# A change to a kernel

A Trainium2 kernel in Tile. Each change is traced through the code before it is run; then its result is given, and at the end why.

## The inputs

From the reference program:

~~~python
D_MODEL = 1024
BATCH = 1
SEQ = 256
DEPTH = 1
MIX_WIDTH = D_MODEL
MLA_WIDTH = MIX_WIDTH // 2
RET_WIDTH = MIX_WIDTH - MLA_WIDTH
MLA_HEADS = 4
MLA_NOPE_DIM = 128
MLA_ROPE_DIM = 64
MLA_QK_DIM = MLA_NOPE_DIM + MLA_ROPE_DIM
MLA_V_DIM = MLA_WIDTH // MLA_HEADS
MLA_Q_RANK = 256
MLA_KV_RANK = 128
Q_BLOCK = 128
RET_HEADS = 4
RET_HEAD_DIM = RET_WIDTH // RET_HEADS
RET_CHUNK = 128
MEM_TOKENS = 256
CROSS_HEADS = 4
CROSS_HEAD_DIM = D_MODEL // CROSS_HEADS
N_GROUPS = 4
EXPERTS_PER_GROUP = 8
N_EXPERTS = N_GROUPS * EXPERTS_PER_GROUP
TOP_K = 2
EXPERT_FF = 256
ROPE_BASE = 10000.0
EPS = 1e-6
NEG_INF = -1e30
IN_SPLITS = (MLA_Q_RANK, MLA_KV_RANK, MLA_ROPE_DIM, RET_WIDTH, RET_WIDTH, RET_WIDTH, RET_WIDTH)
IN_COLS = sum(IN_SPLITS)
DEPTH_2 = 2
HEAD_DIM = 64
FOX_HEADS = 8
FOX_WIDTH = FOX_HEADS * HEAD_DIM
POOL_GROUPS = 4
POOL_WINDOWS = (2, 4, 8, 16)
POOL_WIDTH = D_MODEL - FOX_WIDTH
POOL_GROUP_DIM = POOL_WIDTH // POOL_GROUPS
RWKV_HEADS = D_MODEL // HEAD_DIM
def setup_inputs(seed=0):
    out = dict(first_inputs(seed))
    for name, value in second_inputs(seed + 1).items():
        if name != "x":
            out[name + "_2"] = value
    return out
def setup_inputs(seed=0):
    import zlib
    import numpy as np
    out = dict(_drawn_inputs(seed))
    spreads = {}
    factors = {'mla_q_norm_g': 7.082,
     'mla_kv_norm_g': 8.0,
     'mla_q_qk_g': 8.0,
     'mla_k_qk_g': 8.0,
     'ret_gn_g': 13.815,
     'cross_norm_g': 8.0,
     'mem_norm_g': 4.01,
     'cross_q_qk_g': 4.271,
     'cross_k_qk_g': 4.673,
     'hy_f_bias_2': 21.808,
     'hy_q_gain_2': 118.944,
     'hy_k_gain_2': 123.4,
     'rw_k_k_2': 200.0,
     'rw_ln_b_2': 200.0,
     'moe_norm_g': 8.0,
     'router_b_group': 8.0,
     'router_b_expert': 8.0,
     'ffn_norm_2': 3.246,
     'hy_pool_scale_2': 33.063,
     'rw_w0_2': 3.654,
     'rw_w1_2': 8.0,
     'rw_w2_2': 8.0,
     'rw_a0_2': 2.776,
     'rw_a1_2': 3.354,
     'rw_a2_2': 3.321,
     'rw_k_a_2': 20.662,
     'rw_r_k_2': 2.979,
     'rw_ln_w_2': 44.842}
    for name, (base, spread) in spreads.items():
        noise = np.random.default_rng([zlib.crc32(name.encode()), seed]).standard_normal(out[name].shape)
        drawn = base * np.exp(spread * noise) if base else spread * noise
        out[name] = __import__('jax').numpy.asarray(drawn.astype(out[name].dtype))
    for name, factor in factors.items():
        out[name] = (out[name] * factor).astype(out[name].dtype)
    return out
~~~

## The kernel

This version passes the check below. Parts that the changes do not touch are left out, as marked.

~~~python
import math
from contextlib import ExitStack
from itertools import chain
import numpy as np
import concourse.bass as bass
import concourse.tile as tile
from concourse import mybir
F32 = mybir.dt.float32
F32R = mybir.dt.float32r
I32 = mybir.dt.int32
AF = mybir.ActivationFunctionType
ALU = mybir.AluOpType
AX = mybir.AxisListType
PSUM = bass.MemoryType.PSUM
P = 128
# ... lines 16 to 40 left out
    tt = np.arange(T)
# ... lines 42 to 81 left out
def pack(inp):
    r = {"cols": np.concatenate([np.asarray(inp[n]).reshape(-1, P).T for n, _ in COLS], axis=1)}
# ... lines 84 to 92 left out
    def __init__(self, b, nk, tag, bufs, pool=None):
# ... lines 94 to 111 left out
class Block:
    def __init__(self, ctx, tc, I, C, out, dbg=None, phases="ABCDEFG"):
        self.ctx, self.tc, self.nc, self.I, self.C, self.out = ctx, tc, tc.nc, I, C, out
# ... lines 115 to 117 left out
        self.wp = e(tc.tile_pool(name="wp", bufs=1))
# ... lines 119 to 153 left out
        elif "B" in phases:
            with self.right("pS") as self.sp:
# ... lines 156 to 174 left out
    def nm(self, s="t"):
        self.n += 1
        return f"{s}_{self.n}"
    def t(self, shape, tag, bufs=1, dt=F32):
# ... lines 179 to 181 left out
        return self.pp.tile([P, 512], F32, tag="s2", bufs=self.n2, name=self.nm("s2"))[:p, :n]
    def s4(self, n, p=P):
        return self.pp.tile([P, 1024], F32, tag="s4", bufs=self.n4, name=self.nm("s4"))[:p, :n]
    def psa(self, w=512):
        return self.pa.tile([P, 512], F32, tag="acc", name=self.nm("acc"))[:, :w]
    def psb(self, w=512, p=P):
        return self.pb.tile([P, 512], F32, tag="ps", name=self.nm("ps"))[:p, :w]
# ... lines 189 to 194 left out
    def mm(self, out, lhsT, rhs, start, stop):
        return self.nc.tensor.matmul(out, lhsT, rhs, start=start, stop=stop, skip_group_check=True)
# ... lines 197 to 203 left out
    def act(self, out, in_, func=AF.Copy, **kw):
        self.nc.scalar.activation(out, in_, func, **kw)
    def tt(self, out, a, b, op):
        self.nc.vector.tensor_tensor(out, a, b, op)
# ... lines 208 to 214 left out
    def rstd(self, ssq, scale, eps, bufs=2):
        n = ssq.shape[1]
        v = self.t([P, 16], "rs_v", 4)[:, :n]
        self.ts(v, ssq, scale, eps, ALU.mult, ALU.add)
# ... lines 219 to 276 left out
    def lin_tm(self, *a):
        for _ in self.lin_tm_g(*a):
# ... lines 279 to 281 left out
    def fill(self, n):
        for _ in range(n):
# ... lines 284 to 299 left out
        at = 0
# ... lines 301 to 310 left out
    def to_fm(self, src, nk, f, t, k0=0):
        for b in range(0, nk, 4):
# ... lines 313 to 316 left out
            pv = ps.rearrange("p (k c) -> p k c", k=m)
            self.split_to(*f.blk(k0 + b, m, t * P, (t + 1) * P), pv)
# ... lines 319 to 347 left out
    def ssq_heads(self, src, H, W):
# ... lines 349 to 351 left out
        self.nc.vector.tensor_reduce(ss, sq, AX.X, ALU.add)
        return ss
    def rope_tables(self):
# ... lines 355 to 367 left out
        self.ts(kk, kk, magic, op0=ALU.add)
# ... lines 369 to 372 left out
        for c in (c1, c2, c3):
            self.stt(ang, kk, -c, ang, ALU.mult, ALU.add)
# ... lines 375 to 381 left out
        self.ts(cos, cos, -2.0, 1.0, ALU.mult, ALU.add)
        self.sin, self.cos = sin, cos
    def rope(self, out, x, t, half, H, off):
        c = self.cos[:, t, off : off + half].unsqueeze(1).broadcast_to([P, H, half])
        s = self.sin[:, t, off : off + half].unsqueeze(1).broadcast_to([P, H, half])
# ... lines 387 to 394 left out
        self.tt(out[:, :, half:], o[:, :, half:], m[:, :, half:], ALU.add)
    def softmax(self, ps, n, H, scale, diag=None):
        if diag is None:
            src = ps
        else:
# ... lines 400 to 402 left out
            cb = self.k["causal"].unsqueeze(1).broadcast_to([P, H, P])
            self.tt(s[:, :, diag:], ps[:, :, diag:], cb, ALU.add)
            src = s
        mx = self.t([P, 8], "mx", 4)[:, :H]
        self.nc.vector.tensor_reduce(mx, src, AX.X, ALU.max)
# ... lines 408 to 418 left out
    def phase_a(self, x, with_memory):
        nc, I = self.nc, self.I
# ... lines 421 to 426 left out
        W = I["w_in"][0]
# ... lines 428 to 479 left out
    def lin_res(self, f, w, x, after=None, ts=(0, 1)):
        y = x
        def res(c):
            def go(t, ps):
                self.tt(y[:, t, c * 512 : (c + 1) * 512], ps, x[:, t, c * 512 : (c + 1) * 512], ALU.add)
# ... lines 485 to 490 left out
    def mla(self, cb, fc, gq, gk):
        nc, I = self.nc, self.I
# ... lines 493 to 499 left out
        for t in range(2):
# ... lines 501 to 505 left out
            pr = self.t([P, 1, 64], "prp", 2)
            self.rope(pr, pg.unsqueeze(1), t, 32, 1, 0)
            prs.append(pr)
            sps.append(sp)
        todo = []
        def put(dst, src, w, t, h0, H):
            ts_ = slice(t * P, (t + 1) * P)
# ... lines 513 to 533 left out
        def kv_evac(h0):
            def go(t, ps):
# ... lines 536 to 539 left out
                self.ts(ssk2, ssk, sps[t], op0=ALU.add)
# ... lines 541 to 565 left out
        def scores(t, h0):
            n = P * (t + 1)
            pv = self.psb(2 * n).rearrange("p (h n) -> p h n", h=2)
            qs = slice(t * P, (t + 1) * P)
            for j in range(2):
                h = h0 + 2 * j
                r = slice(h % 2 * 64, h % 2 * 64 + 64)
                self.mm(pv[:, j, :], qTn[:, h, qs], kTn[:, h, :n], True, False)
                self.mm(pv[:, j, :], qTr[r, h // 2, qs], kTr[r, h // 2, :n], False, True)
            return self.softmax(pv, n, 2, scale, t * P)
        def turn(p, t, h0):
            qs = slice(t * P, (t + 1) * P)
# ... lines 578 to 594 left out
    def units(self, scores, turn, us, n, after=None):
# ... lines 596 to 639 left out
    def head_norm(self, dst, gain, c, todo):
        def go(t, ps):
            pv = ps.rearrange("p (h w) -> p h w", h=2)
            r = self.rstd(self.ssq_heads(pv, 2, 256), 1.0 / 256, EPS)
            n = self.t([P, 512], "rr", 4)
            for h in range(2):
                self.stt(n[:, h * 256 : (h + 1) * 256], pv[:, h, :], r[:, h : h + 1], gain)
# ... lines 647 to 655 left out
    def memory(self):
        nc, I = self.nc, self.I
# ... lines 658 to 664 left out
        W = I["cross_w_kv"][0]
        todo = []
        box = {}
        class Lazy:
            def k(_, *a):
# ... lines 670 to 676 left out
    def phase_b(self, x):
        nc, I = self.nc, self.I
# ... lines 679 to 689 left out
        def scores(t, h0):
            qs = slice(t * P, (t + 1) * P)
            pv = self.psb(512).rearrange("p (h n) -> p h n", h=2)
            for j in range(2):
                for k in range(2):
                    self.mm(pv[:, j, :], qT[:, 2 * (h0 + j) + k, qs], self.ckT[:, 2 * (h0 + j) + k, :], k == 0, k == 1)
            return self.softmax(pv, T, 2, 256.0 ** -0.5)
        def turn(p, t, h0):
            qs = slice(t * P, (t + 1) * P)
# ... lines 699 to 716 left out
    def cross_out(self, o, x, after=None):
# ... lines 718 to 736 left out
    def phase_c(self, x, o):
        nc, I = self.nc, self.I
# ... lines 739 to 753 left out
        def half(c):
            sl = slice(c * 512, c * 512 + 512)
            for t in range(2):
                self.act(self.junk()[:, :512], x[:, t, sl], AF.Square, accum_out=ss[:, t, c : c + 1])
            for t in range(2):
# ... lines 759 to 761 left out
                pv = ps.rearrange("p (k c) -> p k c", k=4)
                if t:
                    nc.vector.tensor_copy(xT[t][:, 4 * c : 4 * c + 4, :], pv)
                else:
                    self.act(xT[t][:, 4 * c : 4 * c + 4, :], pv)
                for k in range(4 * c, 4 * c + 4):
                    self.mm(pl[:, t, :], xT[t][:, k, :], wr[:, k, :], k == 0 and t == 0, k == 7)
            if c == 0:
                for t in range(2):
                    nc.gpsimd.tensor_tensor(hm[t][:, sl], x[:, t, sl], gb[:, sl], ALU.mult)
# ... lines 772 to 775 left out
        else:
            with self.right("pS") as self.sp:
# ... lines 778 to 785 left out
        self.tt(s2, ss[:, :, 0], ss[:, :, 1], ALU.add)
# ... lines 787 to 789 left out
        for t in range(2):
            nc.gpsimd.tensor_tensor(hm[t], hm[t], r[:, t : t + 1].broadcast_to([P, D]), ALU.mult)
        lg = self.pp.tile([P, 2, 36], F32, name="lg")
        self.tt(lg, pl, r.unsqueeze(2).broadcast_to([P, 2, 36]), ALU.mult)
        route = self.route(lg, bb, iota)
        A = next(route)
        pp = self.psb(64).rearrange("p (t e) -> p t e", t=2)
# ... lines 797 to 800 left out
        self.ts(pos, A, -1e6, 1e6, ALU.mult, ALU.add)
        self.tt(pos, pos, pp, ALU.add)
        def slots(g):
            m = self.t([P, 2, 4, 32], "Pm", 2)
            es = slice(4 * g, 4 * g + 4)
            for t in range(2):
                self.tt(m[:, t], pos[:, t, es].unsqueeze(2).broadcast_to([P, 4, 32]), iota[:, :32].unsqueeze(1).broadcast_to([P, 4, 32]), ALU.is_equal)
# ... lines 808 to 811 left out
        self.ts(over, pp, 32.0, op0=ALU.is_ge)
        self.tt(over, over, G, ALU.mult)
        acc = [self.psa(512) for _ in range(4)]
        for g in range(8):
            if g == 4:
# ... lines 817 to 821 left out
                nc.vector.tensor_reduce(mx, cnt, AX.X, ALU.max)
# ... lines 823 to 827 left out
            es = slice(4 * g, 4 * g + 4)
            PG = self.t([P, 2, 4, 32], "PG", 2)
            for t in range(2):
                self.tt(PG[:, t], Pm[:, t], G[:, t, es].unsqueeze(2).broadcast_to([P, 4, 32]), ALU.mult)
# ... lines 832 to 871 left out
        for t in range(2):
            for n in range(2):
                sl = slice(n * 512, (n + 1) * 512)
                self.tt(x[:, t, sl], acc[2 * t + n], x[:, t, sl], ALU.add)
# ... lines 876 to 881 left out
    def overflow(self, x, hm, over):
        nc = self.nc
        W = self.I["experts"].rearrange("(g n h) p c -> g n h p c", n=12, h=2)
        ov = over.rearrange("p t (g e) -> p t g e", e=4)
        hT = [self.t([P, 8, P], "xs", 2) for _ in range(2)]
# ... lines 887 to 892 left out
        with self.tc.For_i(0, 8) as g:
            gd = bass.ds(g, 1)
            for e in range(4):
# ... lines 896 to 899 left out
                for b in range(2):
                    c0 = e % 2 * 512 + b * P
                    w = [self.t([P, D], "y", 2).rearrange("p (k f) -> p k f", k=8) for _ in range(2)]
                    for u in range(2):
                        nc.sync.dma_start(w[u], W[gd, 0:8, e // 2, :, c0 + 256 * u : c0 + 256 * u + P].rearrange("g n p f -> p (g n) f"))
                    pg, pu = self.psb(T), self.psb(T)
                    for ps, wt in zip((pg, pu), w):
# ... lines 907 to 910 left out
                    self.tt(h[:, b, :], h[:, b, :], pu, ALU.mult)
                for n in range(2):
# ... lines 913 to 915 left out
                    sl = slice(n * 512, (n + 1) * 512)
                    for t in range(2):
# ... lines 918 to 920 left out
                        self.stt(x[:, t, sl], ps, col[:, t : t + 1], x[:, t, sl], ALU.mult, ALU.add)
    def route(self, lg, bb, iota):
# ... lines 923 to 925 left out
        b2 = lambda ap, n: ap.unsqueeze(2).broadcast_to([P, 2, n])
        by4 = lambda ap: ap.rearrange("p t (g e) -> p t g e", g=4)
        of4 = lambda ap: ap.unsqueeze(3).broadcast_to([P, 2, 4, 8])
        def first_max(v, n, off, nm_):
            mx, oh = tl(nm_ + "m", 2), tl(nm_ + "o", 2, n)
            red(mx, v, AX.X, ALU.max)
            self.tt(oh, v, b2(mx, n), ALU.is_equal)
            self.tt(oh, oh, iota[:, off : off + n].unsqueeze(1).broadcast_to([P, 2, n]), ALU.mult)
            red(mx, oh, AX.X, ALU.max)
            self.tt(oh, oh, b2(mx, n), ALU.is_equal)
            return oh
        def softmax(v, n, nm_):
            mx, e, sm = tl(nm_ + "x", 2), tl(nm_ + "e", 2, n), tl(nm_ + "s", 2)
            red(mx, v, AX.X, ALU.max)
            self.tt(e, v, b2(mx, n), ALU.subtract)
            self.act(e, e, AF.Exp)
            red(sm, e, AX.X, ALU.add)
# ... lines 943 to 947 left out
        self.tt(gbi, gl, bb[:, :4].unsqueeze(1).broadcast_to([P, 2, 4]), ALU.add)
        gs = first_max(gbi, 4, 32, "gm")
        out = tl("gout", 2, 4)
        self.ts(out, gs, -NEG, NEG, ALU.mult, ALU.add)
        lm, sb = tl("lm", 2, 32), tl("sb", 2, 32)
        self.tt(by4(lm), by4(el), of4(out), ALU.add)
        self.tt(sb, lm, bb[:, 4:].unsqueeze(1).broadcast_to([P, 2, 32]), ALU.add)
        o1 = first_max(sb, 32, 36, "t1")
        self.stt(sb, o1, 2 * NEG, sb, ALU.mult, ALU.add)
        o2 = first_max(sb, 32, 36, "t2")
        A, G = tl("A", 2, 32), tl("G", 2, 32)
        self.tt(A, o1, o2, ALU.add)
# ... lines 960 to 963 left out
        red(gw, gp, AX.X, ALU.add)
# ... lines 965 to 967 left out
        red(sm, G, AX.X, ALU.add)
# ... lines 969 to 982 left out
    def lin_fm(self, *a):
        for _ in self.lin_fm_g(*a):
# ... lines 985 to 995 left out
    def phase_d(self, x):
        nc, I = self.nc, self.I
        I = {k[:-2]: v for k, v in I.items() if k.endswith("_2")}
# ... lines 999 to 1013 left out
        W = I["hy_w_in"][0]
# ... lines 1015 to 1017 left out
        def head_evac(dst, g):
            def go(t, ps):
                pv = ps.rearrange("p (h w) -> p h w", h=8)
                r = self.rstd(self.ssq_heads(pv, 8, 64), 1.0 / 64, EPS)
                n = self.t([P, 512], "hn", 4)
                nv = n.rearrange("p (h w) -> p h w", h=8)
                self.tt(nv, pv, r.unsqueeze(2).broadcast_to([P, 8, 64]), ALU.mult)
                self.tt(nv, nv, g.unsqueeze(1).broadcast_to([P, 8, 64]), ALU.mult)
# ... lines 1026 to 1028 left out
        def f_evac(t, ps):
            z = self.t([P, 8], "fz", 2)
            self.tt(z, ps, fb, ALU.add)
# ... lines 1032 to 1066 left out
        def scores(t, h0, par):
            n, H = P * (t + 1), 4 // (t + 1)
            qs = slice(t * P, (t + 1) * P)
            pv = self.psb(H * n).rearrange("p (h n) -> p h n", h=H)
            r = slice(64 * par, 64 * par + 64)
            for j in range(H):
                h = h0 + 2 * j + par
                self.mm(pv[:, j, :], qT[r, h // 2, qs], kT[r, h // 2, :n], True, False)
                self.mm(pv[:, j, :], sel[:, h * P : (h + 1) * P], nct[:, :n], False, True)
            return self.softmax(pv, n, H, 1.0, t * P)
        def turn(p, t, h0, par):
            H = 4 // (t + 1)
            hs = slice(h0 + par, h0 + 2 * H, 2)
# ... lines 1080 to 1100 left out
        for h0 in range(0, 8, 4):
            po = self.psb(512)
            for h in range(h0, h0 + 4):
                r = slice(h % 2 * 64, h % 2 * 64 + 64)
# ... lines 1105 to 1112 left out
    def phase_f(self, x):
        nc = self.nc
        I = {k[3:-2]: v[0] for k, v in self.I.items() if k.startswith("rw_")}
# ... lines 1116 to 1130 left out
        for b in range(4):
# ... lines 1132 to 1137 left out
            s = slice(2 * b, 2 * b + 2)
            self.tt(dF[:, s, 1:], hF[:, s, : T - 1], hF[:, s, 1:], ALU.subtract)
            self.ts(dF[:, s, 0:1], hF[:, s, 0:1], -1.0)
        def mix(i):
            f = self.new_f()
            for b in range(0, 8, 2):
                xm = self.s2(512).rearrange("p (k c) -> p k c", k=2)
                for k in range(2):
                    c = i * 8 + b + k
                    self.stt(xm[:, k, :], dF[:, b + k, :], mu[:, c : c + 1], hF[:, b + k, :], ALU.mult, ALU.add)
                self.split_to(*f.blk(b, 2), xm)
            return f
        def rows(ap, n, extra=None):
# ... lines 1151 to 1153 left out
            if extra is not None:
                nc.sync.dma_start(r[n : n + 1], extra.unsqueeze(0))
# ... lines 1156 to 1214 left out
        for t in range(2):
            for i in range(0, 8, 2):
# ... lines 1217 to 1219 left out
                pv = pc.rearrange("p (b c j) -> p b c j", b=2, c=2)
                for d, sc in ((ep, 1.0), (em, -1.0)):
                    self.act(d[:, i : i + 2, 2 * t : 2 * t + 2, :], pv, AF.Exp, scale=sc)
        Dc = self.pp.tile([P, 8, 3], F32, name="Dc")
        self.tt(Dc, ep[:, :, 0:3, 64], em[:, :, 1:4, 0], ALU.mult)
# ... lines 1225 to 1228 left out
        arx = lambda x_, sl: ar[:, sl, :, x_, :].rearrange("p i c t -> p (i c) t")
        for j in range(4):
            sl = slice(2 * j, 2 * j + 2)
            self.tt(arx(1, sl), arx(1, sl), fl(ep[:, sl, :, 1:65]), ALU.mult)
        v0 = k4("v0")
        UV = [None, None, k4("UV", "uv", 2), k4("UV", "uv", 2)]
        Ks = lambda q: slice(64 * q, 64 * q + 64)
        Us = lambda q: slice(64 - 64 * q, 128 - 64 * q)
        def v_evac(c):
            cs = slice(c * 512, c * 512 + 512)
            def go(t, ps):
                if t:
                    for q in range(2):
                        self.act(UV[2 + q][Ks(q), cs], ps[Ks(q)])
# ... lines 1243 to 1258 left out
        def k_evac(j, ps):
            sl = slice(2 * j, 2 * j + 2)
            sq, am, bo = self.s2(512), self.s2(512), self.s2(512)
            for b in range(2):
                i = 2 * j + b
                bs = slice(b * T, (b + 1) * T)
                self.act(sq[:, bs], ps[:, bs], AF.Square, scale=kkc[:, i : i + 1])
                self.act(kkF[:, i].rearrange("p c t -> p (c t)"), ps[:, bs], AF.Copy, scale=kkc[:, i : i + 1])
                self.ts(am[:, bs], av[:, i].rearrange("p c t -> p (c t)"), -1.0, kac[:, i : i + 1], ALU.add, ALU.mult)
# ... lines 1268 to 1271 left out
            self.act(nx, nr.unsqueeze(3).broadcast_to([P, 2, 4, 64]), AF.Sqrt)
# ... lines 1273 to 1276 left out
            kk = fl(kkF[:, sl])
            self.tt(kk, kk, p3(pn), ALU.mult)
            self.stt(arx(0, sl), kk, -1.0, fl(ep[:, sl, :, 0:64]), ALU.mult, ALU.mult)
            self.tt(kk, kk, fl(av[:, sl]), ALU.mult)
            self.tt(kk, kk, fl(em[:, sl, :, 1:65]), ALU.mult)
            self.stt(am, am, 1.0, ps, ALU.add, ALU.mult)
            self.tt(fl(kT[:, sl]), p3(am), fl(em[:, sl, :, 1:65]), ALU.mult)
            for b in range(2):
                i = 2 * j + b
                bs = slice(b * T, (b + 1) * T)
# ... lines 1287 to 1289 left out
        gt = [self.wp.tile([P, CW], F32, tag="w", bufs=NRAW, name=self.nm("gt")) for _ in range(2)]
        gs_ = []
        for b, n in ((0, P), (1, 32)):
            gs_.append(small_split(n))
            self.split_to(*gs_[b], gu[b])
        gss = [rows(I["g2"][b * P : b * P + n, :], n) for b, n in ((0, P), (1, 32))]
        for t in range(2):
            for c in range(2):
                po = self.psa(512)
                for b in range(2):
                    self.mm3(po, [q[:, t * P : (t + 1) * P] for q in gs_[b]], gss[b][c], b == 0, b == 1)
                self.act(gt[t][:, c * 512 : c * 512 + 512], po)
        Lc, Lo, Ll, Xl, XC = (k32(n) for n in ("Lc", "Lo", "Ll", "Xl", "XC"))
        nc.gpsimd.memset(Xl, 0.0)
        nc.gpsimd.memset(Xl.rearrange("p a b -> p (a b)")[:, 0 : 1024 : 33], 1.0)
        gm = c_["gmask"]
        for hh in range(2):
            rh = slice(64 * hh, 64 * hh + 64)
            for p in range(2):
                ps = self.psb(512).rearrange("p (n x) -> p n x", n=8)
                for q in range(2):
                    c = 2 * p + q
                    for i in range(8):
                        self.mm(ps[Us(q), i, :], bT[rh, i, c, :], ar[rh, i, c, 0, :], True, True)
                    for b in range(2):
                        r = slice(Us(q).start + 32 * b, Us(q).start + 32 * b + 32)
                        self.act(Lc[r, 16 * p + hh : 16 * p + 16 : 2, :], ps[r, :, 32 * b : 32 * b + 32])
        for hh in range(2):
            rh = slice(64 * hh, 64 * hh + 64)
            pl = self.psb(512).rearrange("p (n s) -> p n s", n=16)
            for p in range(2):
                for q in range(2):
                    r = slice(Us(q).start + 32, Us(q).start + 64)
                    for i in range(8):
                        self.mm(pl[r, 8 * p + i, :], ar[rh, i, 2 * p + q, 0, 32:64], bT[rh, i, 2 * p + q, 0:32], True, True)
                    self.act(Lo[r, 16 * p + hh : 16 * p + 16 : 2, :], pl[r, 8 * p : 8 * p + 8, :])
        nc.vector.transpose(Ll, Lc.rearrange("p n t -> p t n"))
        for s in range(31):
            n, m = 31 - s, s + 1
            pr = self.s2(n * m).rearrange("p (a b) -> p a b", a=n)
            self.tt(pr, Ll[:, m:, s : s + 1].broadcast_to([P, n, m]), Xl[:, s : s + 1, 0:m].broadcast_to([P, n, m]), ALU.mult)
            self.tt(Xl[:, m:, 0:m], Xl[:, m:, 0:m], pr, ALU.add)
        G = [k8(s).rearrange("p (h x) -> p h x", h=16) for s in (2, 3, 4, 0)]
        for c in range(4):
            nc.gpsimd.memset(G[c][Us(c % 2), :, 0:64], 0.0)
        def products(c):
            q = c % 2
            parts = (Ks(q), slice(0, 64)), (slice(0, P), slice(64, P))
            for hh in range(2):
                rh = slice(64 * hh, 64 * hh + 64)
                for i0 in (0, 4):
                    ps = self.psa(512).rearrange("p (n x) -> p n x", n=4)
                    for i in range(i0, i0 + 4):
                        self.mm(ps[Ks(q), i - i0, :], kT[rh, i, c, :], ar[rh, i, c, :, :].rearrange("p x t -> p (x t)"), True, True)
                        self.mm(ps[Us(q), i - i0, 64:], bT[rh, i, c, :], ar[rh, i, c, 1, :], True, True)
                    for r, cs_ in parts:
                        self.act(G[c][r, 2 * i0 + hh : 2 * i0 + hh + 7 : 2, cs_], ps[r, :, cs_])
                    yield
            for r, cs_ in parts:
                m = gm[r, P * q + cs_.start : P * q + cs_.stop].unsqueeze(1)
                nc.gpsimd.tensor_tensor(G[c][r, :, cs_], G[c][r, :, cs_], m.broadcast_to([m.shape[0], 16, 64]), ALU.mult)
        BK = [k4("BK") for c in range(3)]
        def turned(c):
            for i0 in (0, 4):
                ps = self.psa(512)
                for i in range(i0, i0 + 4):
                    for rows_, src in ((Us(c % 2), bT), (Ks(c % 2), kT)):
                        self.mm(ps[rows_, (i - i0) * P : (i - i0 + 1) * P], src[:, i, c, :], self.ident, True, True)
                self.act(BK[c][:, i0 * P : (i0 + 4) * P], ps)
                yield
        uv = k8(6)
        for c in range(2):
            UV[c] = uv[:, c * D : c * D + D]
            nc.gpsimd.tensor_copy(UV[c][Ks(c)], v0[Ks(c)])
        for c in range(4):
            nc.gpsimd.memset(UV[c][Us(c % 2)], 0.0)
        self.fillers(products(0), turned(0), products(1), turned(1), products(2), turned(2), products(3))
        self.fill(16)
        YC = k32("YC")
        nc.vector.transpose(XC.rearrange("p n t -> p t n"), Xl)
# ... lines 1370 to 1388 stand in the diff
        h8 = lambda ap: ap.rearrange("p (h c) -> p h c", h=8)
        for p in range(2):
            for hb in range(2):
                for q in range(2):
                    bq = bon[Ks(q), p, 8 * hb : 8 * hb + 8].unsqueeze(2).broadcast_to([64, 8, 64])
                    pool(h8(gb[p][hb][Ks(q)]), h8(UV[2 * p + q][Ks(q), hb * 512 : hb * 512 + 512]), bq, ALU.mult)
        for hb in range(2):
            sl = slice(hb * 512, (hb + 1) * 512)
            ln = [self.s2(512) for _ in range(2)]
            for n in range(2):
                nc.gpsimd.dma_start(ln[n], self.I["rowF"][n * D + hb * 512 : n * D + hb * 512 + 512].partition_broadcast(P))
            for p in range(2):
                pool(gb[p][hb], gb[p][hb], ln[1], ALU.add)
                pool(gb[p][hb], gb[p][hb], gt[p][:, sl], ALU.mult)
                pool(gt[p][:, sl], ln[0], gt[p][:, sl], ALU.mult)
        Rp = [k4("R") for q in range(2)]
        for q in range(2):
            nc.gpsimd.memset(Rp[q][Ks(q)], 0.0)
        Ss = [k4("S").rearrange("p (i v) -> p i v", i=8) for _ in range(3)]
# ... lines 1408 to 1414 stand in the diff
        hs_ = lambda h: slice(h * 64, h * 64 + 64)
        cs = lambda h: slice(h % 8 * 64, h % 8 * 64 + 64)
        for p in range(2):
            ys = [self.psa(512) for _ in range(2)]
            yss.append(ys)
            for q in range(2):
                c = 2 * p + q
                def with_state(out, x_, hb):
# ... lines 1423 to 1459 stand in the diff
                self.tt(z, z, gt[p][:, hb * 512 : hb * 512 + 512], ALU.mult)
                self.tt(z, z, gb[p][hb], ALU.add)
                self.to_fm(z, 4, o, p, 4 * hb)
            with self.tc.issue_after(inverse.ins):
                self.lin_res(o, I["w_o"], x, ts=(p,))
        self.n2, self.n4, self.nf, self.nw, self.sw = 8, 4, 4, 3, 1024
        return x
    def ffn(self, x, l):
        nc, I = self.nc, self.I
        self.nw = 5
        wg, wu, wd = (I[f"ffn_w_{n}_2"][l] for n in ("gate", "up", "down"))
        f = self.norm_fm([x[:, 0, :], x[:, 1, :]], self.col["ffn_norm_2"][:, 8 * l : 8 * l + 8])
        F = wg.shape[1]
        acc = [self.psa(512) for _ in range(4)]
        n = F // 256
        for c in range(n):
            pg, pu = self.psb(512), self.psb(512)
            for ps, w in ((pg, wg), (pu, wu)):
                for k0 in (0, 4):
                    self.fm_acc(ps, self.wsplit(self.wchunk(w, k0, 4, c * 256, 256)), f, k0, 4, 8)
            h = self.s2(512)
            self.act(h, pg, AF.Silu)
            self.tt(h, h, pu, ALU.mult)
            hv = h.rearrange("p (b c) -> p b c", b=2)
            h12 = self.split(hv, "h", 2)
            for b in range(2):
                w12 = self.wsplit(self.wchunk(wd, 2 * c + b, 1, 0, D))
                for t in range(2):
                    for m in range(2):
                        self.mm3(
                            acc[2 * t + m],
                            [h12[s][:, b, t * P : (t + 1) * P] for s in range(2)],
                            [w[:, m * 512 : (m + 1) * 512] for w in w12[0]],
                            c + b == 0,
                            c == n - 1 and b == 1,
                        )
        for t in range(2):
            for m in range(2):
                sl = slice(m * 512, (m + 1) * 512)
                self.tt(x[:, t, sl], acc[2 * t + m], x[:, t, sl], ALU.add)
        return x
    def group_norm(self, ps, H, W, eps):
        nc = self.nc
        st = self.t([P, 8, 6], "gst", 2)[:, :H, :]
        mv = self.t([P, 8, 2], "gmv", 2)[:, :H, :]
        for h in range(H):
            nc.vector.bn_stats(st[:, h, :], ps[:, h * W : (h + 1) * W])
        for h in range(H):
            nc.vector.bn_aggr(mv[:, h, :], st[:, h, :])
        r = self.rstd(mv[:, :, 1], 1.0, eps)
        y = self.s2(512)
        nb = self.t([P, 8], "gnb", 2)[:, :H]
        self.stt(nb, mv[:, :, 0], -1.0, r)
        for h in range(H):
            sl = slice(h * W, (h + 1) * W)
            if h % 2:
                self.ts(y[:, sl], ps[:, sl], r[:, h : h + 1], nb[:, h : h + 1], ALU.mult, ALU.add)
            else:
                self.act(y[:, sl], ps[:, sl], AF.Identity, scale=r[:, h : h + 1], bias=nb[:, h : h + 1])
        return y
_INS = """x mem positions w_in mla_w_uq mla_w_ukv w_out cross_w_q cross_w_kv cross_w_o ffn_w_gate_2 ffn_w_up_2 ffn_w_down_2 hy_w_in_2 hy_pool_w_2
hy_pool_scale_2 hy_w_out_2 rw_w_r_2 rw_w_k_2 rw_w_v_2 rw_w0_2 rw_w1_2 rw_w2_2 rw_a1_2 rw_a2_2 rw_g1_2 rw_g2_2 rw_w_o_2
router_b_group router_b_expert moe_norm_g hy_q_gain_2 hy_k_gain_2 hy_f_bias_2
router experts cols rowA rowB rowC rowD rowF""".split()
def kernel(**inputs):
    import concourse.bacc as bacc
    from concourse.bass_utils import run_bass_kernel_spmd
    nc = bacc.Bacc("TRN2", target_bir_lowering=False, num_devices=1)
    arrays, I, C = {}, {}, {}
    inputs = {k: np.asarray(v) for k, v in inputs.items()}
    inputs.update(pack(inputs))
    for name in _INS:
        a = np.ascontiguousarray(inputs[name])
        arrays[f"in_{name}_dram"] = a
        I[name] = nc.dram_tensor(f"in_{name}_dram", a.shape, mybir.dt.from_np(a.dtype), kind="ExternalInput").ap()
    for name, a in make_consts().items():
        arrays[f"c_{name}_dram"] = a
        C[name] = nc.dram_tensor(f"c_{name}_dram", a.shape, mybir.dt.from_np(a.dtype), kind="ExternalInput").ap()
    out = nc.dram_tensor("out_0_dram", (1, T, D), F32, kind="ExternalOutput").ap()
    with tile.TileContext(nc) as tc:
# ... lines 1540 to 1543 left out
~~~

## The check

Each version is built for the chip and then run in the instruction-level simulator with its race detector on. The run must end, and the outputs must be finite and agree with the reference within bounds. A version can fail by a data race, a semaphore race, a deadlock, NaN or inf, wrong values, a read of memory that it has not written, or a refusal by the build. The simulator fills memory that was never written with NaN and refuses most reads of bytes that still belong to an earlier tile. Tile gives a tile its slot at its first write; tiles of one tag take their slots in the order in which the code first writes them, while other ready work may be reordered; a deadlock over slots is found when the kernel is built. The race detector takes semaphore waits and drains, with what follows from them, as order. Queue order serves between TensorE's matmuls and transposes, except in the row-tile case below; on another engine it does not order a compute instruction's write after an earlier compute instruction's read, whatever the distance. It also counts as data races, when nothing orders them, two engines on one PSUM bank and 32-partition quadrant, reads included; two matmuls from different row tiles of one tiling mode into one bank and quadrant; and two Pool instructions in which different Q7 cores both read or both write the same 16 partitions, the cores being counted from each operand's start partition. A wait on an engine's compute instruction covers its earlier compute instructions. Most reads of SBUF or PSUM bytes last written under another tensor's name are refused, padding included.

## Change 1, to the kernel above

~~~diff
--- before.py
+++ after.py
@@ -1370,19 +1370,19 @@
         inverse = nc.vector.transpose(YC.rearrange("p n s -> p s n"), Xl.rearrange("p t s -> p s t"))
         X = [self.pp.tile([P, D], F32R, tag="f1", bufs=self.nf, name=self.nm("X")).bitcast(F32).rearrange("p (n t) -> p n t", n=16) for _ in range(2)]
         P1 = Ll
-        for q in range(2):
-            b0 = slice(Us(q).start, Us(q).start + 32)
-            b1 = slice(Us(q).start + 32, Us(q).start + 64)
-            for p in range(2):
-                ns = slice(16 * p, 16 * p + 16)
+        for p in range(2):
+            ns = slice(16 * p, 16 * p + 16)
+            for q in range(2):
+                b0 = slice(Us(q).start, Us(q).start + 32)
+                b1 = slice(Us(q).start + 32, Us(q).start + 64)
                 nc.gpsimd.memset(X[p][b1, :, 0:32], 0.0)
-                self.act(X[p][b0, :, 0:32], XC[b0, ns])
-                self.act(X[p][b1, :, 32:64], XC[b1, ns])
                 for lhs, rk_, rhs, dst in ((Lo, b1, XC, P1[b0, ns]), (YC, b0, P1, X[p][b0, :, 32:64])):
                     ps = self.psb(512).rearrange("p (n s) -> p n s", n=16)
                     for n in range(16):
                         self.mm(ps[b0, n, :], lhs[rk_, 16 * p + n, :], rhs[rk_, 16 * p + n, :], True, True)
                     nc.vector.tensor_copy(dst, ps[b0])
+                self.act(X[p][b0, :, 0:32], XC[b0, ns])
+                self.act(X[p][b1, :, 32:64], XC[b1, ns])
         self.fill(100)
         gb = [[self.s2(512) for _ in range(2)] for _ in range(2)]
         pool = nc.gpsimd.tensor_tensor
@@ -1408,7 +1408,7 @@
         for S1 in Ss:
             nc.gpsimd.memset(S1[0:64, :, 64:128], 0.0)
             nc.gpsimd.memset(S1[64:128, :, 0:64], 0.0)
-        Sc = self.pp.tile([P, 8, 64], F32, name="Sc")
+        Sc = [self.pp.tile([P, 4, 64], F32, name="Sc") for _ in range(2)]
         S = None
         o = self.new_f()
         yss = []
@@ -1423,37 +1423,38 @@
                     for i in range(4 * hb, 4 * hb + 4):
                         self.mm(out[:, (i - 4 * hb) * P : (i - 4 * hb + 1) * P], ar[:, i, c, x_, :], S[:, i, :], False, i == 4 * hb + 3)
                 for hb in range(2):
+                    sl = slice(hb * 512, hb * 512 + 512)
+                    heads = range(8 * hb, 8 * hb + 8)
                     pr = self.psb(512)
-                    for h in range(8 * hb, 8 * hb + 8):
+                    for h in heads:
                         self.mm(pr[Us(q), cs(h)], G[c][:, h, 0:64], UV[c][:, hs_(h)], h == 8 * hb, c == 0)
                     if c:
                         with_state(pr[Us(q)], 0, hb)
-                    self.act(Rp[q][Us(q), hb * 512 : hb * 512 + 512], pr[Us(q)])
-                for hb in range(2):
+                    self.act(Rp[q][Us(q), sl], pr[Us(q)])
                     pu = self.psb(512)
-                    for h in range(8 * hb, 8 * hb + 8):
+                    for h in heads:
                         self.mm(pu[Us(q), cs(h)], X[p][:, h, :], Rp[q][:, hs_(h)], True, True)
-                    nc.vector.tensor_copy(UV[c][Us(q), hb * 512 : hb * 512 + 512], pu[Us(q)])
-                if c < 3:
-                    pS = self.psb(512)
-                    for h in range(16):
-                        r = slice(64 * (h % 2), 64 * (h % 2) + 64)
-                        self.mm(pS[r, h // 2 * 64 : h // 2 * 64 + 64], BK[c][:, h * 64 : h * 64 + 64], UV[c][:, h * 64 : h * 64 + 64], True, True)
-                    pv = pS.rearrange("p (i v) -> p i v", i=8)
-                    if c:
-                        self.tt(Sc, pv, Sc, ALU.add)
-                        pv = Sc
-                    self.tt(Sc, pv, Dc[:, :, c].unsqueeze(2).broadcast_to([P, 8, 64]), ALU.mult)
-                    S1 = Ss[c]
-                    self.act(S1[0:64, :, 0:64], Sc[0:64])
-                    self.act(S1[64:128, :, 64:128], Sc[64:128])
+                    nc.vector.tensor_copy(UV[c][Us(q), sl], pu[Us(q)])
+                    if c < 3:
+                        i4 = slice(4 * hb, 4 * hb + 4)
+                        pS = self.psb(256)
+                        for h in heads:
+                            r = slice(64 * (h % 2), 64 * (h % 2) + 64)
+                            self.mm(pS[r, (h // 2 - 4 * hb) * 64 : (h // 2 - 4 * hb + 1) * 64], BK[c][:, h * 64 : h * 64 + 64], UV[c][:, hs_(h)], True, True)
+                        pv = pS.rearrange("p (i v) -> p i v", i=4)
+                        if c:
+                            self.tt(Sc[hb], pv, Sc[hb], ALU.add)
+                            pv = Sc[hb]
+                        self.tt(Sc[hb], pv, Dc[:, i4, c].unsqueeze(2).broadcast_to([P, 4, 64]), ALU.mult)
+                        self.act(Ss[c][0:64, i4, 0:64], Sc[hb][0:64])
+                        nc.vector.tensor_copy(Ss[c][64:128, i4, 64:128], Sc[hb][64:128])
                 for hb in range(2):
                     y = ys[hb][Ks(q)]
                     for h in range(8 * hb, 8 * hb + 8):
                         self.mm(y[:, cs(h)], G[c][:, h, 64:128], UV[c][:, hs_(h)], h == 8 * hb, c == 0)
                     if c:
                         with_state(y, 1, hb)
-                S = S1
+                S = Ss[c] if c < 3 else None
         for p in range(2):
             for hb in range(2):
                 z = self.group_norm(yss[p][hb], 8, 64, 64e-5)
~~~

### Trace

1. The diff, in order.
 - Hunk 1: the loops over `p` and `q` trade places. The two `self.act` copies from `XC` into `X[p]` move behind the two matmul rounds. Touched: `X[p]` (tag "f1"), `P1` (= `Ll`), `Lo`, `YC`, `XC`, PSUM tag "ps".
 - Hunk 2: `Sc`, one tile `[P, 8, 64]`, becomes a list of two tiles `[P, 4, 64]`, both with `name="Sc"` and no tag or `bufs`.
 - Hunk 3a: the two `hb` loops (pr/Rp, then pu/UV) merge into one.
 - Hunk 3b: the state update moves inside `hb`, with `pS` of 256 columns, `i4`, `Sc[hb]`, and a VectorE copy for the lower half of `Ss[c]`.
 - Hunk 3c: `S = Ss[c] if c < 3 else None`.

2. Hunk 1, coverage of `X`. With `Us(0)` = 64..127: b0 = 64..95, b1 = 96..127. With `Us(1)` = 0..63: b0 = 0..31, b1 = 32..63. For each (p, q) four pieces are written: b1 columns 0:32 by memset, b0 columns 32:64 by `tensor_copy`, b0 columns 0:32 and b1 columns 32:64 by ScalarE. Over two `q` this fills 128 partitions × 64 columns of each of 16 heads. First writes are X[0], then X[1], by the memset, the same order as before. Coverage is whole.

3. Hunk 1, does a matmul read something now written later? Round one reads `Lo[b1]` and `XC[b1]`; round two reads `YC[b0]` and `P1[b0]`. Neither reads `X`, so the delayed ScalarE copies feed only the later `pu` matmuls. `P1[b0, ns]` is written by `nc.vector.tensor_copy(dst, ps[b0])` before round two reads it. `YC` and `XC` come whole from the transposes above. The old contents of `Ll` are read by the `Xl` loop on VectorE before; Tile tracks that overlap. No missing producer.

4. Hunk 1, row tiles in one bank. Round one uses row group b1 and round two row group b0, but each takes its own `self.psb(512)`. Reuse of a "ps" slot waits for the copy that read the earlier tile, and that copy waited for its matmuls. So two row tiles are never both open in one bank.

5. Hunk 3a, indices. For hb = 0 `heads` is 0..7, `sl` 0:512; `hs_(7)` = 448:512. For hb = 1 heads 8..15, `hs_(8)` = 512:576, the first of `sl` 512:1024. `pu` for hb reads `Rp[q][:, hs_(h)]` only within `sl`, which `self.act(Rp[q][Us(q), sl], pr[Us(q)])` has just written; the `Ks(q)` half is memset 0.0. Merging the loops loses no input.

6. Hunk 3a, `with_state(pr[Us(q)], 0, hb)` reads `S[:, i, :]` for i = 4·hb..4·hb+3. It needs only the hb half of `Ss[c-1]`. The accumulating flags are unchanged: start at h == 8·hb, later heads start False into disjoint columns of a bank whose bits the first cleared.

7. Hunk 3b, `pS`. For hb = 1, h = 8: h // 2 − 4 = 0, columns 0:64; h = 15: 7 − 4 = 3, columns 192:256. Even heads go to partitions 0..63, odd to 64..127. Every matmul has start True and stop True. By the Trainium skill's PSUM page, `first_mm` clears bits of the bank in the written quadrants, not data, so packed single matmuls keep each other's results. All 256 columns × 128 partitions are written before the read.

8. Hunk 3b, legality. `self.tt(Sc[hb], pv, Sc[hb], ALU.add)` has one PSUM input; the multiply by `Dc[:, i4, c]` has at most one. `Dc` is `[P, 8, 3]`, `i4` gives 4, broadcast to `[P, 4, 64]`: shapes agree. The VectorE copy of `Sc[hb][64:128]` has a single SBUF input. `Ss[c]` off-diagonal blocks are memset zero; diagonal blocks are written for i4 = 0:4 and 4:8. Numbers match the old computation.

9. Hunk 3c. At c = 3, `S` becomes None; nothing after reads `S`. At c = 0..2 it names the `Ss[c]` just filled. Harmless.

10. Hunk 2, the slots of `Sc`. Do both tiles have storage of their own? Tiles of one tag share the pool's `bufs` slots, and with no tag given the tag falls back to the tile's name: "Sc" for both. The neighbours that need several live tiles pass a tag with `bufs`, for example `tag="f1", bufs=self.nf`, and a unique `self.nm(...)`. Here neither is given, so the count is that of the pool `pp`. Its creation is in a left-out line; `wp` is printed with `bufs=1`, and single-name tiles in `pp` such as `Dc` and `lg` are consistent with one slot each. The rest follows for one slot.

11. Slot trace with one slot. At c = 0, hb = 0, `self.tt(Sc[hb], pv, Dc...)` is the first write of Sc[0]; it takes the slot. At c = 0, hb = 1, the same line is the first write of Sc[1]; it must wait until Sc[0] is released. Sc[0] is released after all its accessors, the last being at c = 2, hb = 0: the `tt` add and multiply and the two copies into `Ss[2]`.

12. Can reordering reach those accessors without Sc[1]? The hb = 0 data path by itself needs only hb = 0 halves (step 6), so data alone gives no cycle. The "ps" tiles give one. Their first writes follow code order: c = 1 has pr0, pu0, pS0, pr1, pu1, pS1, then c = 2 has pr0. The first write of pu1 at c = 1 reads `Rp[q][:, hs_(h)]` for heads 8..15, evacuated from pr1, to which `with_state` adds `Ss[0][:, 4:8, :]`. Those blocks come from Sc[1]. So pu1 at c = 1 waits for Sc[1].

13. Closing the cycle: Sc[1] waits for Sc[0]'s release; that needs c = 2, hb = 0, whose pr0 is first written after pu1 of c = 1; pu1 needs `Ss[0]` upper heads, which need Sc[1]. Nothing in the cycle depends on engine speed. More "ps" banks do not help, as the order of first writes is fixed. In the old code there was one `Sc` tile, so no second claimant existed.

14. Weighing. Hunks 1, 3a, 3b and 3c close on data, coverage and legality. The one fault is the pair of live tiles under the name "Sc": with one slot, the build should find a deadlock over slots, on every schedule. What remains open is the `bufs` of `pp` and the fallback of the tag to the name; two slots, or separate tags, would let the change pass. The forecast is a deadlock found at the build.

Verdict before the run: it deadlocks (chance of passing: 12 in 100).

### Result

The version deadlocked.

~~~text
DeadlockException: Deadlock detected!
Tile ws_2061_9955 (needed by I-9957, InstTensorCopy from kernel.py::233) is waiting for a slot of tag 'w1' of pool 'pF' (bufs=3); all of that tag's slots are held by ws_2054_9935, ws_2056_9939, ws_2059_9951.
Tile w_2074_9999 (needed by I-10000, InstDMACopy from kernel.py::242) is waiting for a slot of tag 'w' of pool 'wp' (bufs=5); all of that tag's slots are held by gt_1892_8701, gt_1893_8702, w_2058_9949, w_2063_9965, w_2068_9981.
Tile Sc_9491 (needed by I-9559, InstTensorTensor from kernel.py::207) is waiting for a slot of tag 'Sc' (without tag= or offset=, a tile's tag is its name) of pool 'pF' (bufs=1); all of that tag's slots are held by Sc_9490.
If the tiles on a line above must be live at the same time, raise bufs= for their tag or give some of them another tag.
  line 1540, in kernel: with tile.TileContext(nc) as tc:
~~~

## Trying a fix

Steps 10 to 13 found this: `Sc_9491` is `Sc[1]`, `Sc_9490` is `Sc[0]`, and tag 'Sc' of pool 'pF' has bufs=1. The 'w1' and 'w' waits are likely downstream of it. Both halves need slots; the list's allocation line can supply two.

~~~diff
--- before.py
+++ after.py
@@ -1409,5 +1409,5 @@
             nc.gpsimd.memset(S1[0:64, :, 64:128], 0.0)
             nc.gpsimd.memset(S1[64:128, :, 0:64], 0.0)
-        Sc = [self.pp.tile([P, 4, 64], F32, name="Sc") for _ in range(2)]
+        Sc = [self.pp.tile([P, 4, 64], F32, tag="Sc", bufs=2, name=self.nm("Sc")) for _ in range(2)]
         S = None
         o = self.new_f()
~~~

With `bufs=2`, `Sc[1]` takes its slot without waiting for `Sc[0]`, so the cycle opens. Two tiles of 4 × 64 fp32 take 2 × 1024 bytes per partition, the 2048 bytes of the old `[P, 8, 64]` tile, so space should not grow. What remains is a second slot cycle behind the first, in "ps" or the weight tags, or a race in the reordered loops; the traced data paths show none. A pass is likely. Chance of passing: 87 in 100.

The patched version passed the check.

The run confirms that a second slot under tag "Sc" removes the deadlock, and that nothing behind it stops the build or the simulator; the patched version was not run on a chip. The waits on 'w1' and 'w', which the try called likely downstream, went away with those tags untouched. The patch cures the fault and gives up no part of the change.

## Why change 1 failed

Tiles of one tag share that tag's slots, and the message states that without `tag=` or `offset=` a tile's tag is its name. Two tiles that must be live together under one name therefore need two slots, or two tags.

Before the change `Sc` was a single tile, written again in place for each `c`, so no second tile claimed its slot.

On a chip. The build stops while the instructions are being ordered, so no program exists and nothing reaches a chip.

The trace in hindsight. The forecast was right, and step 10 decided it. Steps 10 and 11 assumed one slot because the creation of `pp` is left out; the message settles that, and the fallback of the tag to the name. The cycle of steps 12 and 13 agrees with the message, which does not name the "ps" link. The lines on 'w1' and 'w' were not foreseen. Of the two cures that step 14 left open, two slots or separate tags, the patched version settles the first: with two slots the change passes.

To carry over. When one tile is split into several that live at the same time, check that each has its own tag, or its own name where no tag is given, or that `bufs` covers them, because an untagged tile's tag is its name.
